# A change to a kernel

A Trainium2 kernel in raw Bass. Each change is traced through the code before it is run; then its result is given, and at the end why.

## The inputs

From the reference program:

~~~python
D_MODEL = 1024
BATCH = 1
SEQ = 512
DEPTH = 1
DEC_BATCH = 8
DEC_SEQ = 4
PAST_LEN = 4096
PAGE_SIZE = 128
S5_WIDTH = D_MODEL // 2
S5_GROUP = 16
S5_GROUPS = S5_WIDTH // S5_GROUP
S5_STATE = 64
CONV_WIDTH = D_MODEL // 2
CONV_K = 31
N_MEM = 256
XA_HEADS = 4
XA_HEAD_DIM = D_MODEL // 8
XA_WIDTH = XA_HEADS * XA_HEAD_DIM
N_BRANCH = 3
IN_WIDTH = S5_WIDTH + 2 * CONV_WIDTH + XA_WIDTH + N_BRANCH * D_MODEL
PEER_HEADS = 8
PEER_NKEYS = 128
PEER_N_EXPERTS = PEER_NKEYS * PEER_NKEYS
PEER_KEY_DIM = D_MODEL // 4
PEER_HALF = PEER_KEY_DIM // 2
PEER_TOPK = 16
PEER_BLOCK = 256
RMS_EPS = 1e-6
LN_EPS = 1e-5
kernel_name = 'hybrid_s5_conformer_memxattn_peer_step'
~~~

The reference program's inputs, by name, type and shape:

~~~text
x_prompt: float32 [1, 512, 1024]
x_sample: float32 [8, 4, 1024]
mem_prompt: float32 [1, 256, 1024]
state_ssm_re: float32 [1, 8, 32, 64]
state_ssm_im: float32 [1, 8, 32, 64]
state_conv: float32 [1, 8, 30, 512]
cache_mem_k: float32 [1, 8, 256, 4, 128]
cache_mem_v: float32 [1, 8, 256, 4, 128]
norm1_g: float32 [1, 1024]
w_in: float32 [1, 1024, 5120]
b_in: float32 [1, 5120]
s5_log_dt: float32 [1, 32]
s5_a_re: float32 [1, 32, 64]
s5_a_im: float32 [1, 32, 64]
s5_b_re: float32 [1, 32, 64, 16]
s5_b_im: float32 [1, 32, 64, 16]
s5_c_re: float32 [1, 32, 16, 64]
s5_c_im: float32 [1, 32, 16, 64]
s5_d: float32 [1, 32, 16]
s5_glu_w: float32 [1, 512, 512]
s5_glu_b: float32 [1, 512]
w_s5_proj: float32 [1, 512, 1024]
conv_dw_w: float32 [1, 31, 512]
conv_dw_b: float32 [1, 512]
conv_ln_g: float32 [1, 512]
conv_ln_b: float32 [1, 512]
w_conv_proj: float32 [1, 512, 1024]
mem_norm_g: float32 [1, 1024]
w_mem_k: float32 [1, 1024, 512]
w_mem_v: float32 [1, 1024, 512]
w_xa_proj: float32 [1, 512, 1024]
w_out: float32 [1, 1024, 1024]
norm2_g: float32 [1, 1024]
peer_w_q: float32 [1, 1024, 2048]
peer_sub_keys: float32 [1, 2, 128, 128]
peer_u: float32 [1, 16384, 1024]
peer_v: float32 [1, 16384, 1024]
final_norm_g: float32 [1024]
~~~

## The kernel

This version passes the check below. Parts that the changes do not touch are left out, as marked.

~~~python
from contextlib import ExitStack
import concourse.bass as bass
from concourse import mybir
F32 = mybir.dt.float32
I32 = mybir.dt.int32
U32 = mybir.dt.uint32
ALU = mybir.AluOpType
ACT = mybir.ActivationFunctionType
AX = mybir.AxisListType
P = 128
D = 1024
KD = D // P
HALF = 512 // P
SEQ, NB, NT = 512, 8, 4
# ... lines 15 to 25 left out
MEM = 256
PH = 8
TOPK = 16
TILES = SEQ // P
RMS_EPS, LN_EPS = 1e-6, 1e-5
PI = 3.141592653589793
TWO_PI_HI = 6.28125
# ... lines 33 to 38 stand in the diff
    COLS[_name] = (_at, _n)
    _at += _n
N_CONST = _at
N_S5 = 3 * G + 4 * G * CG
JOBS = (["ssm", "ssx"] + [f"k{c}" for c in range(4)] + ["v"]
        + [f"{a}{c}" for c in range(4) for a in ("ag", "ai")]
        + [f"u{c}" for c in range(4)]
# ... lines 46 to 53 left out
JOB_NUMBER = {n: i for i, n in enumerate(JOBS)}
GATE0 = len(JOBS)
_after = _after_jobs = GATE0 + 4 * LOOP_JOBS
TAIL = [f"o{c}" for c in range(8)] + ["ss2"] + [f"{a}{t}" for t in range(5) for a in ("xt", "ht")]
# ... lines 58 to 60 left out
ROUTE0 = _after + len(TAIL)
# ... lines 62 to 64 left out
WS = 6
# ... lines 66 to 71 left out
LOADED_BEFORE = {n: JOB_NUMBER["v" if LOADS[i - WS][0] == "v" else LOADS[i - WS]]
# ... lines 73 to 75 left out
def hybrid_step(nc, a, o):
    ctx = ExitStack()
    with ctx:
        def sem(name):
            return ctx.enter_context(nc.semaphore(name))
        arena = ctx.enter_context(nc.sbuf_tensor("arena", [P, 52992], F32))
        pairs = [ctx.enter_context(nc.psum_tensor(f"pair{i}", [P, 2, 512], F32)) for i in range(4)]
        ubuf = nc.dram_tensor("ubuf", [G * CG, TOK], F32, kind="Internal").ap()
        ybuf = nc.dram_tensor("ybuf", [G * CG, TOK], F32, kind="Internal").ap()
        def at(start, *shape):
            n = 1
            for x in shape:
                n *= x
            v = arena[:, start:start + n]
            names = "abcd"[:len(shape)]
            if len(shape) > 1:
                v = v.rearrange(f"p ({' '.join(names)}) -> p {' '.join(names)}",
                                **{x: s for x, s in zip(names[1:], shape[1:])})
            return v
        wring = at(0, WS, 1024)
# ... lines 96 to 106 left out
        Y = at(R + 14336 + 4160, G, NC)
        Ys = at(R + 14336 + 4160 + 2048, G, NB)
        h2T = at(R + 14336, KD, TOK)
        U = at(R + 22016, G, NC)
# ... lines 111 to 148 left out
        xbT = at(6144, KD, 5 * P)
        h2 = at(11264, 5, D)
# ... lines 151 to 157 left out
        xb = at(44320, 5, D)
        expert = at(49440, 5 * PH, TOPK).bitcast(U32)
        gate = at(50080, 5 * PH, TOPK)
# ... lines 161 to 165 left out
        idx_s = at(Q0 + 128, 32).bitcast(U32)
        gate_s = at(Q0 + 160, 32)
        fold = at(Q0 + 192, 32)
        esum, ers = at(Q0 + 224, 1), at(Q0 + 225, 1)
        fss, frs = at(Q0 + 226, 1), at(Q0 + 227, 1)
        iota16 = at(Q0 + 228, TOPK)
        qbuf = at(4096, 2, 5 * P)
        cand = at(5376, 16, 16)
        eq = at(5632, 16, 16)
        tv = at(5888, 2, TOPK)
        tif = at(5920, 2, TOPK)
        tiu = at(5952, 2, TOPK).bitcast(U32)
        cv = at(5984, TOPK)
        ciu = at(6000, TOPK).bitcast(U32)
        hlu = at(6016, 2, TOPK).bitcast(U32)
# ... lines 181 to 188 stand in the diff
            s = COLS[name][0] + i
            return const[:, s:s + n]
        consts_in, s5_in, x_in, mem_in, h0_in = (sem(n) for n in ("consts_in", "s5_in", "x_in", "mem_in", "h0_in"))
        w_in = [sem(f"w_in{i}") for i in range(WS)]
        full = [sem(f"full{i}") for i in range(4)]
        free = [sem(f"free{i}") for i in range(4)]
        made = sem("made")
        pool_step, dve_step, conv_step, scan_step, route_step = (sem(n) for n in (
            "pool_step", "dve_step", "conv_step", "scan_step", "route_step"))
        msq_ok, xsq_ok, rms_ok, m_ok, n_ok = (sem(n) for n in ("msq_ok", "xsq_ok", "rms_ok", "m_ok", "n_ok"))
        epad_ok, s5_scan_in = sem("epad_ok"), sem("s5_functions_ok")
        ain_zero, ain_ok, conv_out, mem_out, state_out = (sem(n) for n in (
            "ain_history_in", "ain_ok", "conv_out", "mem_out", "state_out"))
        t_zero, t_in = sem("t_zero"), sem("t_in")
        us_zero, ubuf_ok, u_ok, scan_ok, ybuf_ok, y_in = (sem(n) for n in (
            "us_zero", "ubuf_ok", "u_in_chunks", "scan_ok", "ybuf_ok", "y_in"))
        max_ok, p_ok = sem("max_ok"), sem("p_ok")
        cin = [sem(f"cache_in{i}") for i in range(3)]
        c_used = [sem(f"cache_used{i}") for i in range(3)]
        zz_ok, zg_ok, lnx_ok, lsq_ok, lr_ok, cact_ok = (sem(n) for n in (
# ... lines 209 to 215 stand in the diff
            "u_used", "v_used", "gel_ok", "w_ok", "idxv_ok", "diag_ok"))
        slot_free = sem("slot_free")
        acc_step, acc_ok, fsq_ok, fms_ok, frt_ok, yt_ok, yt_out = (sem(n) for n in (
            "acc_step", "acc_ok", "fsq_ok", "fms_ok", "frt_ok", "yt_ok", "yt_out"))
        block = ctx.enter_context(nc.Block())
        def pair(name):
            return pairs[JOB[name][0]]
        def filled(eng, name):
            p, n = JOB[name]
            eng.wait_ge(full[p], n + 1)
            return pairs[p]
        def emptied(eng, name):
            p, n = JOB[name]
# ... lines 229 to 234 stand in the diff
            return p[:, :, 0:HT]
        def halves(v):
            return v.rearrange("p (a b) -> p a b", a=2)
        def utq(j):
            v = ut[:, j, :]
            return (v[:, 0:SEQ].rearrange("p (j c) -> p j c", j=L),
                    v[:, SEQ:].rearrange("p (t b) -> p t b", t=NT))
        def finish_act(act, t, rows):
# ... lines 243 to 249 stand in the diff
        def _(sp):
            sp.dma_start(s5p, a["s5_pack"]).then_inc(s5_in, 16)
            sp.dma_start(memT, a["mem_t"]).then_inc(mem_in, 16)
            sp.dma_start(const, a["consts"]).then_inc(consts_in, 16)
            sp.dma_start(nT, a["x_t"]).then_inc(x_in, 16)
            def load(name, src, k=KD):
                s, n = LOAD[name]
                if n:
                    before = LOADED_BEFORE[name]
                    sp.wait_ge(full[before % 4], before // 4 + 1)
                sp.dma_start(wring[:, s, 0:k * P], src).then_inc(w_in[s], 16)
# ... lines 261 to 264 left out
            sp.dma_start(h0.rearrange("p a b c -> p (a b c)"), a["h0"]).then_inc(h0_in, 16)
            for j in range(4):
                load(f"ag{j}", a["w_in"][8 + j])
                load(f"ai{j}", a["w_in"][4 + j])
            for j in range(4):
                load(f"u{j}", a["w_in"][j])
# ... lines 271 to 273 left out
            for n in range(2 * NB):
                if n >= 3:
                    sp.wait_ge(c_used[n % 3], n // 3)
                src = a["cache_k"][n] if n < NB else a["cache_v"][n - NB]
                sp.dma_start(cring[:, n % 3, :], src).then_inc(cin[n % 3], 16)
            for j in range(4):
                load(f"glu{j}", a["glu_w"][j], HALF)
            with sp.Fori(0, 4) as i:
                for r in range(2):
                    for b in range(6):
                        n = WGATE0 + 6 * r + b
                        s = n % WS
                        job = GATE0 + 6 * r + b - 6
                        sp.wait_ge(full[job % 4], job // 4 + 1 + 3 * i)
                        if b < 3:
                            sp.dma_start(wring[:, s, :], a["w_in"][bass.ds(16 + 8 * b + r + 2 * i, 1)]
                                         .rearrange("a p n -> (a p) n")).then_inc(w_in[s], 16)
                        else:
                            sp.dma_start(wring[:, s, 0:512], a["proj"][b - 3][bass.ds(r + 2 * i, 1)]
                                         .rearrange("a p n -> (a p) n")).then_inc(w_in[s], 16)
            for j in range(8):
                load(f"o{j}", a["w_out"][j])
                if j == 3:
                    sp.wait_ge(zz_ok, 4)
                    sp.wait_ge(state_out, 32)
                    sp.dma_start(h2T, a["x_t"]).then_inc(x2_in, 16)
            for b in range(4):
                before = JOB_NUMBER[f"o{b + 2}"]
                sp.wait_ge(full[before % 4], before // 4 + 1)
# ... lines 303 to 314 stand in the diff
                rows = P if t < TILES else NB * NT
                sp.dma_start(o["y"][t * P:t * P + rows, :], ytile[0:rows, :]).then_inc(yt_out, 16)
            sp.wait_ge(yt_out, 16 * (TILES + 1))
            sp.wait_ge(conv_out, 16 * (1 + HALF))
            sp.wait_ge(mem_out, 32)
            sp.wait_ge(state_out, 32)
        def loads_before_route(s):
            return (WROUTE0 - s + WS - 1) // WS
        @block.gpsimd
        def _(pool):
# ... lines 325 to 383 left out
            def gather_u(n, par):
                pool.wait_ge(routed, n + 1)
                for j in range(TOPK):
                    first = isinstance(n, int) and n == 0 and j < RING
                    if not first:
                        pool.wait_ge(u_used, TOPK * n + (j - RING + 1))
                        pool.sem_inc(slot_free, 1)
                    pool.indirect_dma_start(uring[:, j % RING, :], None, a["peer_u"],
                                            bass.IndirectOffsetOnAxis(ap=idx_u[:, par, j:j + 1], axis=0)
                                            ).then_inc(u_in[j % RING], 16)
            def gather_v(n, par):
                pool.wait_ge(idxv_ok, n + 1)
                for j in range(TOPK):
                    first = isinstance(n, int) and n == 0 and j < RING
                    if not first:
                        pool.wait_ge(v_used, TOPK * n + (j - RING + 1))
                        pool.sem_inc(slot_free, 1)
                    pool.indirect_dma_start(vring[:, j % RING, :], None, a["peer_v"],
                                            bass.IndirectOffsetOnAxis(ap=idx_v[:, par, j:j + 1], axis=0)
# ... lines 403 to 430 stand in the diff
                                        bass.IndirectOffsetOnAxis(ap=idx_s[:, j:j + 1], axis=0)
                                        ).then_inc(v_in[j % RING], 16)
        @block.tensor
        def _(pe):
            def begin(name):
                p, n = JOB[name]
                if n:
                    pe.wait_ge(free[p], n)
                return pairs[p]
            def loaded(name):
                s, n = LOAD[name]
                pe.wait_ge(w_in[s], 16 * (n + 1))
                return wring[:, s, :].rearrange("p (k m) -> p k m", m=P)
            def product(ps, w, rhs, k, step=True):
                for j in range(k):
                    for h in range(2):
                        mm = pe.matmul(ps[:, h, 0:HT], w[:, j, :], rhs[:, j, h * HT:(h + 1) * HT],
                                       start=(j == 0), stop=(j == k - 1))
                return mm
            def weighted(name, rhs, k=KD):
                w = loaded(name)
                ps = begin(name)
                product(ps, w, rhs, k).then_inc(full[JOB[name][0]], 1)
# ... lines 454 to 458 left out
            mm.then_inc(full[0], 1)
# ... lines 460 to 465 left out
            mm.then_inc(full[1], 1)
            pe.wait_ge(m_ok, KD)
            for j in range(4):
# ... lines 469 to 472 left out
                mm.then_inc(full[JOB[f"k{j}"][0]], 1)
# ... lines 474 to 480 left out
            mm.then_inc(full[JOB["v"][0]], 1)
            pe.wait_ge(n_ok, KD)
# ... lines 483 to 493 left out
            mm.then_inc(full[JOB["T"][0]], 1)
            for b in range(4):
# ... lines 496 to 498 left out
                mm.then_inc(full[JOB[f"ET{b}"][0]], 1)
# ... lines 500 to 502 left out
            for e in range(2):
                for h in range(2):
# ... lines 505 to 508 left out
                    mm.then_inc(full[JOB[f"z{e}{h}"][0]], 1)
            for j in range(4):
                weighted(f"q{j}", nT)
            def channel_sums(name, src):
# ... lines 513 to 519 left out
                mm.then_inc(full[JOB[name][0]], 1)
# ... lines 521 to 564 left out
            mm.then_inc(full[JOB["ys"][0]], 1)
# ... lines 566 to 568 left out
            mm.then_inc(full[JOB["zs"][0]], 1)
            pe.wait_ge(scan_ok, 1)
            for h in range(2):
# ... lines 572 to 576 left out
                mm.then_inc(full[JOB[f"y{h}"][0]], 1)
# ... lines 578 to 588 left out
            mm.then_inc(full[JOB["ss_s"][0]], 1)
            pe.wait_ge(full[JOB["ss_s"][0]], JOB["ss_s"][1] + 1)
# ... lines 591 to 595 left out
            mm.then_inc(full[JOB["ss_t"][0]], 1)
# ... lines 597 to 600 left out
            mm.then_inc(full[JOB["ss_p"][0]], 1)
# ... lines 602 to 614 left out
            mm.then_inc(full[JOB["ss_o"][0]], 1)
# ... lines 616 to 622 left out
            with pe.Fori(0, 4) as i:
                for r in range(2):
                    for b in range(6):
                        job, ld = GATE0 + 6 * r + b, WGATE0 + 6 * r + b
                        p, s = job % 4, ld % WS
                        pe.wait_ge(w_in[s], 16 * (ld // WS + 1) + 32 * i)
                        pe.wait_ge(free[p], job // 4 + 3 * i)
                        w = wring[:, s, :].rearrange("p (k m) -> p k m", m=P)
                        mm = product(pairs[p], w, nT if b < 3 else (zg, cact, qT)[b - 3], KD if b < 3 else HALF)
                        mm.then_inc(full[p], 1)
            pe.wait_ge(merged_ok, 2 * KD)
# ... lines 634 to 636 left out
            for k in range(KD):
                pe.wait_ge(h2sq_ok, k + 1)
                for h in range(2):
                    mm = pe.matmul(ps[:, h, 0:HT], ones, h2sq[:, k, h * HT:(h + 1) * HT],
                                   start=(k == 0), stop=(k == KD - 1))
            mm.then_inc(full[JOB["ss2"][0]], 1)
            pe.wait_ge(xbT_ok, KD)
            for t in range(TILES + 1):
                ps = flat(begin(f"xt{t}"), 1024)
                for k in range(KD):
                    mm = pe.transpose(ps[:, k * P:(k + 1) * P], xbT[:, k, t * P:(t + 1) * P], ident)
                mm.then_inc(full[JOB[f"xt{t}"][0]], 1)
                ps = flat(begin(f"ht{t}"), 1024)
                rows = P if t < TILES else NB * NT
                for k in range(KD):
# ... lines 652 to 680 stand in the diff
                    for h in range(2):
                        mm = pe.matmul(pairs[par][:, h, :], diag[:, j % RING, :],
# ... lines 683 to 697 stand in the diff
                for h in range(2):
                    mm = pe.matmul(pairs[0][0:32, h, :], diag[:, j % RING, 0:32],
                                   vring[:, j % RING, h * 512:(h + 1) * 512], start=(j == 0), stop=(j == 31))
                mm.then_inc(v_used, 1)
        @block.scalar
        def _(act):
            act.wait_ge(mem_in, 16)
            for k in range(KD):
                act.activation(msq[:, k, :], memT[:, k, :], ACT.Square).then_inc(msq_ok, 1)
            act.wait_ge(x_in, 16)
            for k in range(KD):
                act.activation(xsq[:, k, :], nT[:, k, :], ACT.Square).then_inc(xsq_ok, 1)
# ... lines 710 to 725 left out
            act.activation(vm.rearrange("p a b -> p (a b)"), flat(ps, 1024), ACT.Copy).then_inc(drained("v"), 1)
# ... lines 727 to 769 left out
            for j in range(HALF):
# ... lines 771 to 774 left out
                act.activation(lsq[:, j, :], cact[:, j, :], ACT.Square).then_inc(lsq_ok, 1)
            scale = float(P) ** -0.5
            for t in range(TILES):
                ps = flat(filled(act, f"as{t}"), 1024).rearrange("p (h m) -> p h m", h=HEADS)
                act.wait_ge(max_ok, t + 1)
                for h in range(HEADS):
                    ins = act.activation(Pm[:, h, :], ps[:, h, :], ACT.Exp, bias=nmx[:, h:h + 1], scale=scale,
                                         accum_out=asum[:, h:h + 1])
                ins.then_inc(drained(f"as{t}"), 1)
# ... lines 784 to 818 left out
            with act.Fori(0, 4) as i:
                for r in range(2):
                    for b in range(3):
                        job = GATE0 + 6 * r + b
                        act.wait_ge(full[job % 4], job // 4 + 1 + 3 * i)
                        act.wait_ge(merged_ok, 2 * r + 4 * i)
                        act.activation(halves(gsg[:, r, b, :]), two(pairs[job % 4]), ACT.Sigmoid,
                                       bias=const[:, bass.ds(16 + 8 * b + r + 2 * i, 1)]
                                       ).then_inc(free[job % 4], 1)
            for k in range(KD):
                emptied(act, f"o{k}")
                act.activation(h2sq[:, k, :], h2T[:, k, :], ACT.Square).then_inc(h2sq_ok, 1)
            emptied(act, "ss2")
            act.activation(h2r, h2r, ACT.Sqrt).then_inc(h2r_ok, 1)
            for t in range(TILES + 1):
                ps = filled(act, f"xt{t}")
                act.activation(xb[:, t, :], flat(ps, 1024), ACT.Copy).then_inc(drained(f"xt{t}"), 1)
# ... lines 836 to 847 stand in the diff
                                       ps[:, 1, SEQ - HT:HT].unsqueeze(1).to_broadcast([P, 3, 32]),
# ... lines 849 to 855 stand in the diff
                act.wait_ge(cdiff, n + 1)
                act.activation(ce, cv, ACT.Exp, accum_out=esum).then_inc(cexp, 1)
            def gelu_of(n, par):
                act.wait_ge(u_used, TOPK * n + TOPK)
                act.activation(gel[:, par, :], dots[:, par, :], ACT.Gelu).then_inc(gel_ok, 1)
            def diags(n, lo, hi):
                for j in range(lo, hi):
                    if not (isinstance(n, int) and n == 0 and j < RING):
                        act.wait_ge(v_used, TOPK * n + (j - RING + 1))
# ... lines 865 to 911 stand in the diff
        @block.vector
        def _(dve):
            steps = [0]
            def link(ins):
                steps[0] += 1
                ins.then_inc(dve_step, 1)
                dve.wait_ge(dve_step, steps[0])
            tt, ts, stt = dve.tensor_tensor, dve.tensor_scalar, dve.scalar_tensor_tensor
# ... lines 920 to 997 left out
            ts(mr, ps[:, 0, 0:MEM], 1.0 / D, RMS_EPS, ALU.mult, ALU.add).then_inc(free[0], 1)
# ... lines 999 to 1001 left out
            for k in range(KD):
                stt(memT[:, k, :], memT[:, k, :], c("gm", k), mr, ALU.mult, ALU.mult).then_inc(m_ok, 1)
            ps = filled(dve, "ssx")
            ts(halves(xr), two(ps), 1.0 / D, RMS_EPS, ALU.mult, ALU.add).then_inc(free[1], 1)
# ... lines 1006 to 1060 left out
            for j in range(HALF):
                ins = stt(halves(cact[:, j, :]), two(ps), -1.0 / 512, halves(cact[:, j, :]), ALU.mult, ALU.add)
# ... lines 1063 to 1066 left out
            for t in range(TILES):
# ... lines 1068 to 1073 left out
                if t == 0:
                    ps = filled(dve, "lnv")
                    ts(halves(lrs), two(ps), 1.0 / 512, LN_EPS, ALU.mult, ALU.add).then_inc(drained("lnv"), 1)
                    dve.wait_ge(lr_ok, 1)
                    link(dve.reciprocal(lrs, lrs))
                    for j in range(HALF):
                        stt(cact[:, j, :], cact[:, j, :], c("lg", j), lrs, ALU.mult, ALU.mult).then_inc(lnx_ok, 1)
# ... lines 1081 to 1086 left out
            with dve.Fori(0, NC // 4) as i:
                for r in range(4):
# ... lines 1089 to 1092 left out
                    for e in range(2):
                        ins = tt(dve_t[:, 1, e * G:(e + 1) * G],
                                 flatZ[:, (1 - e) * G:(2 - e) * G, bass.ds(4 * i + r, 1)]
                                 .rearrange("p a b -> p (a b)"), B8[:, e, :], ALU.mult)
                    ins.then_inc(scan_step, 1)
                    dve.wait_ge(scan_step, n + 1 + per * i)
                    tt(dve_t[:, 0, :], dve_t[:, 0, :], dve_t[:, 1, :], ALU.add).then_inc(scan_step, 1)
                    dve.wait_ge(scan_step, n + 2 + per * i)
                    tt(dst, dst, dve_t[:, 0, :], ALU.add).then_inc(scan_step, 1)
# ... lines 1102 to 1104 left out
            for g in range(G):
                ins = stt(Ys[:, g, :], Us[:, g, :], c("d", g), ps[:, 0, NB * g:NB * (g + 1)], ALU.mult, ALU.add)
            ins.then_inc(drained("ys"), 1)
# ... lines 1108 to 1115 left out
            for h in range(2):
                ps = flat(filled(dve, f"y{h}"), 1024).rearrange("p (g n) -> p g n", g=16)
                for g in range(16):
                    ins = stt(Y[:, 16 * h + g, :], U[:, 16 * h + g, :], c("d", 16 * h + g), ps[:, g, :],
                              ALU.mult, ALU.add)
                ins.then_inc(drained(f"y{h}"), 1)
# ... lines 1122 to 1127 left out
            for j in range(HALF):
                p, n = JOB[f"glu{j}"]
                dve.wait_ge(free[p], n + 1)
                tt(zg[:, j, :], zg[:, j, :], zz[:, j, :], ALU.mult).then_inc(zg_ok, 1)
            mflat = merged.rearrange("p k t -> p (k t)")
            with dve.Fori(0, 4) as i:
                for r in range(2):
                    dst = mflat[:, bass.ds((2 * i + r) * TOK, TOK)]
                    for b in range(3):
                        gj, job = GATE0 + 6 * r + b, GATE0 + 6 * r + 3 + b
                        dve.wait_ge(free[gj % 4], gj // 4 + 1 + 3 * i)
                        dve.wait_ge(full[job % 4], job // 4 + 1 + 3 * i)
                        tt(halves(gtmp if b else dst), halves(gsg[:, r, b, :]), two(pairs[job % 4]), ALU.mult
                           ).then_inc(free[job % 4], 1)
                        dve.wait_ge(free[job % 4], job // 4 + 1 + 3 * i)
                        if b:
                            tt(dst, dst, gtmp, ALU.add).then_inc(merged_ok, 1)
                            dve.wait_ge(merged_ok, 2 * r + b + 4 * i)
            dve.wait_ge(x2_in, 16)
            for j in range(8):
                ps = filled(dve, f"o{j}")
                tt(halves(h2T[:, j, :]), two(ps), halves(h2T[:, j, :]), ALU.add).then_inc(drained(f"o{j}"), 1)
            ps = filled(dve, "ss2")
            ts(halves(h2r), two(ps), 1.0 / D, RMS_EPS, ALU.mult, ALU.add).then_inc(drained("ss2"), 1)
            dve.wait_ge(h2r_ok, 1)
            link(dve.reciprocal(h2r, h2r))
            for k in range(KD):
                link(stt(xbT[:, k, 0:TOK], h2T[:, k, :], c("g2", k), h2r, ALU.mult, ALU.mult))
                dve.tensor_copy(xbT[:, k, TOK:].rearrange("p (r t) -> p r t", r=3),
                                xbT[:, k, SEQ:TOK].unsqueeze(1).to_broadcast([P, 3, 32])).then_inc(xbT_ok, 1)
            dve.wait_ge(iota_ok, 1)
            dve.wait_ge(state_out, 32)
            link(dve.tensor_copy(iota16, iota16.bitcast(I32)))
            link(tt(fold, ident[:, 0:32], ident[:, 32:64], ALU.add))
            link(tt(fold, fold, ident[:, 64:96], ALU.add))
# ... lines 1163 to 1169 stand in the diff
                    ins.then_inc(route_step, 1)
# ... lines 1171 to 1178 stand in the diff
                    v = sw[:, s, :]
                    step(dve.max(tv[:, s, 0:8], v))
                    step(dve.max_index(tiu[:, s, 0:8], tv[:, s, 0:8], v))
                    step(dve.match_replace(v, tv[:, s, 0:8], v, NEG))
                    step(dve.max(tv[:, s, 8:16], v))
                    step(dve.max_index(tiu[:, s, 8:16], tv[:, s, 8:16], v))
                step(tt(cand, tv[:, 0, :].unsqueeze(2).to_broadcast([P, 16, 16]),
                        tv[:, 1, :].unsqueeze(1).to_broadcast([P, 16, 16]), ALU.add))
                cf = cand.rearrange("p a b -> p (a b)")
                step(dve.max(cv[:, 0:8], cf))
                step(dve.max_index(ciu[:, 0:8], cv[:, 0:8], cf))
                step(dve.match_replace(cf, cv[:, 0:8], cf, NEG))
                step(dve.max(cv[:, 8:16], cf))
                step(dve.max_index(ciu[:, 8:16], cv[:, 8:16], cf))
                step(ts(hlu[:, 0, :], ciu, 4, None, ALU.logical_shift_right))
                step(ts(hlu[:, 1, :], ciu, 15, None, ALU.bitwise_and))
                step(dve.tensor_copy(hlf, hlu))
# ... lines 1196 to 1202 stand in the diff
                    step(tt(eq, eq, tif[:, s, :].unsqueeze(1).to_broadcast([P, 16, 16]), ALU.mult))
# ... lines 1204 to 1210 stand in the diff
                    dve.tensor_copy(idx_u[:, par, :], i12[:, 0, :]).then_inc(routed, 1)
                    dve.wait_ge(routed, n + 1)
            def dot(n, par, x):
                for j in range(TOPK):
                    dve.wait_ge(u_in[j % RING], 32 * n + 16 * (j // RING + 1))
                    u = uring[:, j % RING, :]
                    dve.tensor_tensor_reduce(u, u, x, 1.0, 0.0, ALU.mult, ALU.add, dots[:, par, j:j + 1]
                                             ).then_inc(u_used, 1)
            def weigh(n, par):
                dve.wait_ge(gel_ok, n + 1)
                w = gatf[:, bass.ds(n * TOPK, TOPK)]
# ... lines 1222 to 1304 stand in the diff
def kernel(x_prompt, x_sample, mem_prompt, state_ssm_re, state_ssm_im, state_conv,
           cache_mem_k, cache_mem_v, norm1_g, w_in, b_in, s5_log_dt, s5_a_re, s5_a_im,
           s5_b_re, s5_b_im, s5_c_re, s5_c_im, s5_d, s5_glu_w, s5_glu_b, w_s5_proj,
           conv_dw_w, conv_dw_b, conv_ln_g, conv_ln_b, w_conv_proj, mem_norm_g,
           w_mem_k, w_mem_v, w_xa_proj, w_out, norm2_g, peer_w_q, peer_sub_keys,
           peer_u, peer_v, final_norm_g):
# ... lines 1311 to 1322 left out
    x = np.concatenate([np.asarray(x_prompt)[0], np.asarray(x_sample).reshape(NB * NT, D)], 0)
    conv_w = np.asarray(conv_dw_w)[0].T.reshape(HALF, P, TAPS).transpose(1, 0, 2).reshape(P, HALF * TAPS)
    keys = np.asarray(peer_sub_keys)[0].transpose(2, 0, 1).reshape(P, 2 * P)
# ... lines 1326 to 1357 left out
    y, sp, ss, cp, cs, mk, mv = (np.asarray(got[f"out_{k}"]) for k, _ in OUTS)
    def rows(v):
# ... lines 1360 to 1367 left out
~~~

## The check

Each version is built for the chip and then run in the instruction-level simulator with its race detector on. The run must end, and the outputs must be finite and agree with the reference within bounds. A version can fail by a data race, a semaphore race, a deadlock, NaN or inf, wrong values, a read of memory that it has not written, or a refusal by the build. The simulator fills memory that was never written with NaN and refuses most reads of bytes that still belong to an earlier tile.

## Change 1, to the kernel above

~~~diff
--- before.py
+++ after.py
@@ -33,6 +33,7 @@
 TWO_PI_LO = 2 * PI - TWO_PI_HI
 NEG = -3.0e38
 RING = 8
+LAG = 2
 COLS, _at = {}, 0
 for _name, _n in (("b_in", 40), ("g1", 8), ("gm", 8), ("g2", 8), ("glu_b", 4), ("cw", 4 * TAPS),
                   ("cb", 4), ("lg", 4), ("lb", 4), ("d", G), ("keys", 256)):
@@ -181,8 +182,6 @@
         hlf = at(6048, 2, TOPK)
         i12 = at(6080, 2, TOPK)
         ce = at(6112, TOPK)
-        xbcur = at(6144, D)
-        acc = at(7168, D)
         ytile = at(8192, D)
         gf = at(9216, D)
         def c(name, i=0, n=1):
@@ -209,7 +208,7 @@
             "zz_ok", "zg_ok", "lnx_ok", "lsq_ok", "lr_ok", "cact_ok"))
         merged_ok, x2_in, h2sq_ok, h2r_ok, xbT_ok, gf_in, iota_ok = (sem(n) for n in (
             "merged_ok", "x2_in", "h2sq_ok", "h2r_ok", "xbT_ok", "gf_in", "iota_ok"))
-        routed, cdiff, cexp, xload = (sem(n) for n in ("routed", "cdiff", "cexp", "xload"))
+        routed, samples_routed, cdiff, cexp = (sem(n) for n in ("routed", "samples_routed", "cdiff", "cexp"))
         u_in = [sem(f"u_in{i}") for i in range(RING)]
         v_in = [sem(f"v_in{i}") for i in range(RING)]
         u_used, v_used, gel_ok, w_ok, idxv_ok, diag_ok = (sem(n) for n in (
@@ -229,6 +228,9 @@
             eng.wait_ge(free[p], n + 1)
         def drained(name):
             return free[JOB[name][0]]
+        def head_job(head, b):
+            p = 2 + b % 2
+            return p, (ROUTE0 - p + 3) // 4 + b // 2 + 2 * head
         def flat(p, n=TOK):
             return p.rearrange("p a b -> p (a b)")[:, 0:n]
         def two(p):
@@ -243,7 +245,7 @@
             act.wait_ge(acc_ok, t + 1)
             if t:
                 act.wait_ge(yt_out, 16 * t)
-            act.activation(ytile[0:rows, :], acc[0:rows, :], ACT.Square, accum_out=fss[0:rows, :]).then_inc(fsq_ok, 1)
+            act.activation(ytile[0:rows, :], h2[0:rows, t, :], ACT.Square, accum_out=fss[0:rows, :]).then_inc(fsq_ok, 1)
             act.wait_ge(fms_ok, t + 1)
             act.activation(frs[0:rows, :], frs[0:rows, :], ACT.Sqrt).then_inc(frt_ok, 1)
         @block.sync
@@ -303,12 +305,12 @@
                 sp.dma_start(wring[:, b, :], a["peer_q"][b]).then_inc(w_in[b], 16)
             with sp.Fori(1, 4) as i:
                 for b in range(4):
-                    job = ROUTE0 + 4 * (b // 2) + b % 2 - 8
-                    sp.wait_ge(full[job % 4], job // 4 + 1 + 2 * i)
+                    p, n = head_job(2 * i + b // 2 - 2, b % 2)
+                    sp.wait_ge(full[p], n + 1)
                     sp.dma_start(wring[:, b, :], a["peer_q"][bass.ds(4 * i + b, 1)]
                                  .rearrange("a p n -> (a p) n")).then_inc(w_in[b], 16)
-            job = ROUTE0 + 31
-            sp.wait_ge(full[job % 4], job // 4 + 1)
+            p, n = head_job(PH - 1, 1)
+            sp.wait_ge(full[p], n + 1)
             sp.dma_start(gf, a["final_g"].partition_broadcast(P)).then_inc(gf_in, 16)
             for t in range(TILES + 1):
                 sp.wait_ge(yt_ok, t + 1)
@@ -403,28 +405,22 @@
                                             ).then_inc(v_in[j % RING], 16)
             gather_u(0, 0)
             gather_u(1, 1)
-            with pool.Fori(1, 4) as i:
-                gather_u(2 * i, 0)
-                gather_u(2 * i + 1, 1)
-            gather_u(8, 0)
-            gather_v(0, 0)
-            gather_u(9, 1)
-            gather_v(1, 1)
-            with pool.Fori(5, 16) as i:
-                gather_u(2 * i, 0)
-                gather_v(2 * i - PH, 0)
-                gather_u(2 * i + 1, 1)
-                gather_v(2 * i + 1 - PH, 1)
-            with pool.Fori(12, 16) as i:
-                gather_v(2 * i, 0)
-                gather_v(2 * i + 1, 1)
+            for n in range(2):
+                gather_u(n + LAG, n)
+                gather_v(n, n)
+            with pool.Fori(2, TILES * PH // 2) as i:
+                for r in range(2):
+                    gather_u(2 * i + r, r)
+                    gather_v(2 * i + r - LAG, r)
             n = TOPK * TILES * PH
-            pool.wait_ge(routed, TILES * PH + 3)
+            pool.wait_ge(samples_routed, 1)
             for j in range(32):
                 pool.wait_ge(u_used, n + j - RING + 1)
                 pool.indirect_dma_start(uring[:, j % RING, :], None, a["peer_u"],
                                         bass.IndirectOffsetOnAxis(ap=idx_s[:, j:j + 1], axis=0)
                                         ).then_inc(u_in[j % RING], 16)
+            for r in range(2):
+                gather_v(TILES * PH - LAG + r, r)
             for j in range(32):
                 pool.wait_ge(v_used, n + j - RING + 1)
                 pool.indirect_dma_start(vring[:, j % RING, :], None, a["peer_v"],
@@ -652,29 +648,27 @@
                     mm = pe.transpose(ps[0:rows, k * P:(k + 1) * P], h2T[:, k, t * P:t * P + rows], ident)
                 mm.then_inc(full[JOB[f"ht{t}"][0]], 1)
             keys = c("keys", 0, 256).rearrange("p (s k) -> p s k", s=2)
-            with pe.Fori(0, 4) as i:
-                for r in range(2):
-                    for b in range(4):
-                        job = ROUTE0 + 4 * r + b
-                        p = job % 4
-                        pe.wait_ge(free[p], job // 4 + 2 * i)
-                        if b < 2:
-                            s = 2 * r + b
-                            pe.wait_ge(w_in[s], 16 * (loads_before_route(s) + 1) + 16 * i)
-                            w = wring[:, s, :].rearrange("p (k m) -> p k m", m=P)
-                            mm = product(pairs[p], w, xbT, KD)
-                            mm.then_inc(full[p], 1)
-                        else:
-                            qj = job - 2
-                            pe.wait_ge(free[qj % 4], qj // 4 + 1 + 2 * i)
-                            for t in range(TILES + 1):
-                                mm = pe.matmul(flat(pairs[p], 640)[:, t * P:(t + 1) * P],
-                                               qbuf[:, b - 2, t * P:(t + 1) * P], keys[:, b - 2, :],
-                                               start=True, stop=True)
-                            mm.then_inc(full[p], 1)
+            def head_products(i, r):
+                for b in range(4):
+                    p, n = head_job(2 * i + r, b)
+                    pe.wait_ge(free[p], n)
+                    if b < 2:
+                        s = 2 * r + b
+                        pe.wait_ge(w_in[s], 16 * (loads_before_route(s) + 1) + 16 * i)
+                        w = wring[:, s, :].rearrange("p (k m) -> p k m", m=P)
+                        mm = product(pairs[p], w, xbT, KD)
+                        mm.then_inc(full[p], 1)
+                    else:
+                        pq, n = head_job(2 * i + r, b - 2)
+                        pe.wait_ge(free[pq], n + 1)
+                        for t in range(TILES + 1):
+                            mm = pe.matmul(flat(pairs[p], 640)[:, t * P:(t + 1) * P],
+                                           qbuf[:, b - 2, t * P:(t + 1) * P], keys[:, b - 2, :],
+                                           start=True, stop=True)
+                        mm.then_inc(full[p], 1)
             def sum_v(n, par):
                 if not (isinstance(n, int) and n < 2):
-                    pe.wait_ge(acc_step, n)
+                    pe.wait_ge(acc_step, n - 1)
                 for j in range(TOPK):
                     pe.wait_ge(v_in[j % RING], 32 * n + 16 * (j // RING + 1))
                     pe.wait_ge(diag_ok, TOPK * n + j + 1)
@@ -683,15 +677,23 @@
                                        vring[:, j % RING, h * 512:(h + 1) * 512],
                                        start=(j == 0), stop=(j == TOPK - 1))
                     mm.then_inc(v_used, 1)
-            for p in range(4):
-                pe.wait_ge(free[p], (ROUTE0 + 32 - p + 3) // 4)
+            for head in range(4):
+                head_products(head // 2, head % 2)
+            for p in range(2):
+                pe.wait_ge(free[p], (ROUTE0 - p + 3) // 4)
             sum_v(0, 0)
+            head_products(2, 0)
             sum_v(1, 1)
-            with pe.Fori(1, 16) as i:
+            head_products(2, 1)
+            sum_v(2, 0)
+            head_products(3, 0)
+            sum_v(3, 1)
+            head_products(3, 1)
+            with pe.Fori(2, TILES * PH // 2) as i:
                 sum_v(2 * i, 0)
                 sum_v(2 * i + 1, 1)
             n = TOPK * TILES * PH
-            pe.wait_ge(acc_step, TILES * PH)
+            pe.wait_ge(acc_step, TILES * PH - 1)
             for j in range(32):
                 pe.wait_ge(v_in[j % RING], 16 * (2 * TILES * PH + j // RING + 1))
                 pe.wait_ge(diag_ok, n + j + 1)
@@ -836,12 +838,11 @@
                 ps = filled(act, f"ht{t}")
                 rows = P if t < TILES else NB * NT
                 act.activation(h2[0:rows, t, :], flat(ps, 1024)[0:rows, :], ACT.Copy).then_inc(drained(f"ht{t}"), 1)
-            def queries(i, r):
+            def queries(head):
                 for b in range(4):
-                    job = ROUTE0 + 4 * r + b
-                    p = job % 4
+                    p, n = head_job(head, b)
                     ps = pairs[p]
-                    act.wait_ge(full[p], job // 4 + 1 + 2 * i)
+                    act.wait_ge(full[p], n + 1)
                     if b < 2:
                         act.activation(halves(qbuf[:, b, 0:TOK]), two(ps), ACT.Copy)
                         act.activation(qbuf[:, b, TOK:].rearrange("p (r t) -> p r t", r=3),
@@ -849,7 +850,7 @@
                                        ACT.Copy).then_inc(free[p], 1)
                     else:
                         v = sc.rearrange("p (t h) s k -> p t h s k", t=5)
-                        act.activation(v[:, :, bass.ds(2 * i + r, 1), b - 2, :].rearrange("p t h k -> p t (h k)"),
+                        act.activation(v[:, :, head, b - 2, :],
                                        flat(ps, 640).rearrange("p (t k) -> p t k", t=5),
                                        ACT.Copy).then_inc(free[p], 1)
             def exp_of(n):
@@ -865,47 +866,44 @@
                     act.activation(diag[:, j % RING, :], ident, ACT.Copy,
                                    scale=gate.rearrange("p a b -> p (a b)")[:, bass.ds(TOPK * n + j, 1)]
                                    ).then_inc(diag_ok, 1)
+            def step(n, r, first, count=1, head=None):
+                lagging = not (isinstance(n, int) and n < LAG)
+                if lagging:
+                    act.wait_ge(w_ok, n - LAG + 1)
+                    diags(n - LAG, 0, RING)
+                if head is not None:
+                    queries(head)
+                gelu_of(n, r)
+                for x in range(count):
+                    exp_of(first + x)
+                if lagging:
+                    diags(n - LAG, RING, TOPK)
+            for n in range(LAG):
+                queries(n)
+                exp_of(n)
+            for n in range(PH):
+                step(n, n % 2, n + LAG, head=n + LAG if n + LAG < PH else None)
+            for t, first, count in ((1, lambda n: n + LAG, 1), (2, lambda n: 2 * n + LAG - 2 * PH, 2),
+                                    (3, lambda n: n + LAG + PH, 1)):
+                for r in range(2):
+                    step(PH * t + r, r, first(PH * t + r), count)
+                finish_act(act, t - 1, P)
+                with act.Fori(4 * t + 1, 4 * t + 4 - (t == 3)) as i:
+                    for r in range(2):
+                        step(2 * i + r, r, first(2 * i + r), count)
             for r in range(2):
-                queries(0, r)
-                exp_of(r)
-            with act.Fori(1, 4) as i:
-                for r in range(2):
-                    queries(i, r)
-                    gelu_of(2 * i + r - 2, r)
-                    exp_of(2 * i + r)
-            for r in range(2):
-                gelu_of(PH - 2 + r, r)
-                exp_of(PH + r)
-            for t in range(1, TILES):
-                def step(n, r):
-                    act.wait_ge(w_ok, n - PH + 1)
-                    diags(n - PH, 0, RING)
-                    gelu_of(n, r)
-                    exp_of(n + 2)
-                    diags(n - PH, RING, TOPK)
-                if t == 1:
-                    step(PH, 0)
-                    step(PH + 1, 1)
-                with act.Fori(4 * t + (t == 1), 4 * t + 4) as i:
-                    step(2 * i, 0)
-                    step(2 * i + 1, 1)
-                finish_act(act, t - 1, P)
-            with act.Fori(12, 15) as i:
-                for r in range(2):
-                    act.wait_ge(w_ok, 2 * i + r + 1)
-                    diags(2 * i + r, 0, RING)
-                    exp_of(2 * i + r + 10)
-                    diags(2 * i + r, RING, TOPK)
-            act.wait_ge(w_ok, TILES * PH)
-            diags(30, 0, TOPK)
-            diags(31, 0, TOPK)
-            finish_act(act, TILES - 1, P)
+                step(TILES * PH - LAG + r, r, 0, 0)
+            diags(30, 0, RING)
             n = TOPK * TILES * PH
             act.wait_ge(u_used, n + 32)
             act.activation(gel.rearrange("p a b -> p (a b)"), dots.rearrange("p a b -> p (a b)"), ACT.Gelu
                            ).then_inc(gel_ok, 1)
+            diags(30, RING, TOPK)
+            diags(31, 0, TOPK)
             act.wait_ge(w_ok, TILES * PH + 1)
             for j in range(32):
+                if j == RING:
+                    finish_act(act, TILES - 1, P)
                 act.wait_ge(v_used, n + j - RING + 1)
                 act.activation(diag[:, j % RING, 0:32], fold, ACT.Copy, scale=gate_s[:, j:j + 1]).then_inc(diag_ok, 1)
             finish_act(act, TILES, NB * NT)
@@ -1163,7 +1161,7 @@
             link(tt(fold, fold, ident[:, 96:128], ALU.add))
             scf = sc.rearrange("p n s k -> p (n s k)")
             expf, gatf = expert.rearrange("p n k -> p (n k)"), gate.rearrange("p n k -> p (n k)")
-            def route(n, par, head=None, stage=True):
+            def route(n, par, nth, head=None, stage=True):
                 local = [0]
                 def step(ins):
                     local[0] += 1
@@ -1171,8 +1169,8 @@
                     dve.wait_ge(route_step, local[0])
                 if head is not None:
                     for b in (2, 3):
-                        job = ROUTE0 + 4 * head + b
-                        dve.wait_ge(free[job % 4], job // 4 + 1)
+                        p, before = head_job(head, b)
+                        dve.wait_ge(free[p], before + 1)
                 dve.sem_clear(route_step)
                 step(dve.tensor_copy(sw.rearrange("p s k -> p (s k)"), scf[:, bass.ds(n * 2 * P, 2 * P)]))
                 for s in range(2):
@@ -1196,7 +1194,7 @@
                 step(dve.tensor_copy(tif, tiu))
                 step(dve.tensor_copy(i12[:, 0, 0:1], cv[:, 0:1]))
                 ts(cv, cv, i12[:, 0, 0:1], None, ALU.subtract).then_inc(cdiff, 1)
-                dve.wait_ge(cdiff, n + 1)
+                dve.wait_ge(cdiff, nth + 1)
                 for s in range(2):
                     step(tt(eq, hlf[:, s, :].unsqueeze(2).to_broadcast([P, 16, 16]),
                             iota16.unsqueeze(1).to_broadcast([P, 16, 16]), ALU.is_equal))
@@ -1204,7 +1202,7 @@
                     step(dve.tensor_reduce(i12[:, s, :], eq, AX.X, ALU.add))
                 step(stt(i12[:, 0, :], i12[:, 0, :], 128.0, i12[:, 1, :], ALU.mult, ALU.add))
                 step(dve.tensor_copy(expf[:, bass.ds(n * TOPK, TOPK)], i12[:, 0, :]))
-                dve.wait_ge(cexp, n + 1)
+                dve.wait_ge(cexp, nth + 1)
                 step(dve.reciprocal(ers, esum))
                 step(ts(gatf[:, bass.ds(n * TOPK, TOPK)], ce, ers, None, ALU.mult))
                 if stage:
@@ -1222,83 +1220,72 @@
                 tt(w, w, gel[:, par, :], ALU.mult).then_inc(w_ok, 1)
             def stage_v(n, par):
                 dve.tensor_copy(idx_v[:, par, :], expf[:, bass.ds(n * TOPK, TOPK)]).then_inc(idxv_ok, 1)
-            def add_v(n, par):
-                dve.wait_ge(acc_step, n + 1)
+            def add_v(n, par, t):
+                if not (isinstance(n, int) and n == 0):
+                    dve.wait_ge(acc_step, n)
                 dve.wait_ge(v_used, TOPK * n + TOPK)
-                tt(acc, acc, flat(pairs[par], 1024), ALU.add).then_inc(acc_step, 1)
+                tt(h2[:, t, :], h2[:, t, :], flat(pairs[par], 1024), ALU.add).then_inc(acc_step, 1)
             def finish(t, rows):
-                dve.wait_ge(acc_step, min(PH * (t + 1), PH * TILES + 1) + 1)
+                dve.wait_ge(acc_step, min(PH * (t + 1), PH * TILES + 1))
                 dve.sem_inc(acc_ok, 1)
                 dve.wait_ge(fsq_ok, t + 1)
                 ts(frs[0:rows, :], fss[0:rows, :], 1.0 / D, RMS_EPS, ALU.mult, ALU.add).then_inc(fms_ok, 1)
                 dve.wait_ge(frt_ok, t + 1)
                 link(dve.reciprocal(frs[0:rows, :], frs[0:rows, :]))
-                stt(ytile[0:rows, :], acc[0:rows, :], frs[0:rows, 0:1], gf[0:rows, :], ALU.mult, ALU.mult
+                stt(ytile[0:rows, :], h2[0:rows, t, :], frs[0:rows, 0:1], gf[0:rows, :], ALU.mult, ALU.mult
                     ).then_inc(yt_ok, 1)
             for t in range(TILES + 1):
                 emptied(dve, f"ht{t}")
-            route(0, 0, 0)
-            route(1, 1, 1)
-            for i in range(3):
+            for n in range(LAG):
+                route(n, n, n, n)
+            def step(n, r, t, t_lag, nth=None, head=None, sample=None):
+                dot(n, r, xb[:, t, :])
+                if nth is not None:
+                    route(n + LAG, r, nth, head)
+                weigh(n, r)
+                if sample is not None:
+                    route(sample, r, nth + 1, stage=False)
+                if not (isinstance(n, int) and n < LAG):
+                    add_v(n - LAG, r, t_lag)
+                stage_v(n, r)
+            for n in range(PH):
+                step(n, n % 2, 0, 0, n + LAG, n + LAG if n + LAG < PH else None)
+            dve.wait_ge(gf_in, 16)
+            for t, nth, sample in ((1, lambda n: n + LAG, lambda n: None),
+                                   (2, lambda n: 2 * n + LAG - 2 * PH, lambda n: n + 2 * PH),
+                                   (3, lambda n: n + LAG + PH, lambda n: None)):
                 for r in range(2):
-                    dot(2 * i + r, r, xb[:, 0, :])
-                    route(2 * i + r + 2, r, 2 * i + r + 2)
-                    weigh(2 * i + r, r)
-            for r in range(2):
-                dot(6 + r, r, xb[:, 0, :])
-                route(8 + r, r)
-                weigh(6 + r, r)
-            dve.wait_ge(gf_in, 16)
-            dve.wait_ge(w_ok, PH)
-            stage_v(0, 0)
-            stage_v(1, 1)
-            for t in range(1, TILES):
-                if t > 1:
-                    dve.wait_ge(yt_ok, t - 1)
-                ins = dve.tensor_copy(acc, h2[:, t - 1, :])
-                if t == 1:
-                    ins.then_inc(acc_step, 1)
-                dve.tensor_copy(xbcur, xb[:, t, :]).then_inc(xload, 1)
-                dve.wait_ge(xload, t)
-                with dve.Fori(4 * t, 4 * t + 4) as i:
+                    n = PH * t + r
+                    step(n, r, t, t - 1, nth(n), None, sample(n))
+                finish(t - 1, P)
+                with dve.Fori(4 * t + 1, 4 * t + 4 - (t == 3)) as i:
                     for r in range(2):
                         n = 2 * i + r
-                        dot(n, r, xbcur)
-                        route(n + 2, r)
-                        weigh(n, r)
-                        add_v(n - PH, r)
-                        stage_v(n - PH + 2, r)
-                finish(t - 1, P)
-            dve.wait_ge(yt_ok, TILES - 1)
-            dve.tensor_copy(acc, h2[:, TILES - 1, :]).then_inc(xload, 1)
-            dve.wait_ge(xload, TILES)
-            with dve.Fori(12, 15) as i:
-                for r in range(2):
-                    n = 2 * i + r
-                    route(n + 10, r, stage=False)
-                    add_v(n, r)
-                    stage_v(n + 2, r)
-            ef = expf[:, TILES * PH * TOPK:].rearrange("p (j q) -> p j q", q=4)
-            gq = gatf[:, TILES * PH * TOPK:].rearrange("p (j q) -> p j q", q=4)
-            for q in range(4):
-                rows = slice(32 * q, 32 * q + 32)
-                dve.tensor_copy(idx_s[rows, :], ef[rows, :, q])
-                ins = dve.tensor_copy(gate_s[rows, :], gq[rows, :, q])
-            ins.then_inc(routed, 1)
-            dve.wait_ge(routed, TILES * PH + 3)
-            add_v(30, 0)
-            add_v(31, 1)
-            finish(TILES - 1, P)
+                        step(n, r, t, t, nth(n), None, sample(n))
+                if t == 2:
+                    ef = expf[:, TILES * PH * TOPK:].rearrange("p (j q) -> p j q", q=4)
+                    gq = gatf[:, TILES * PH * TOPK:].rearrange("p (j q) -> p j q", q=4)
+                    for q in range(4):
+                        rows = slice(32 * q, 32 * q + 32)
+                        dve.tensor_copy(idx_s[rows, :], ef[rows, :, q])
+                        ins = dve.tensor_copy(gate_s[rows, :], gq[rows, :, q])
+                    ins.then_inc(samples_routed, 1)
+            for r in range(2):
+                step(TILES * PH - LAG + r, r, TILES - 1, TILES - 1)
             for j in range(32):
                 dve.wait_ge(u_in[j % RING], 16 * (2 * TILES * PH + j // RING + 1))
                 u = uring[:, j % RING, :]
                 dve.tensor_tensor_reduce(u, u, xb[:, TILES, :], 1.0, 0.0, ALU.mult, ALU.add,
                                          dots.rearrange("p a b -> p (a b)")[:, j:j + 1]).then_inc(u_used, 1)
             dve.wait_ge(gel_ok, TILES * PH + 1)
+            dve.wait_ge(samples_routed, 1)
             tt(gate_s, gate_s, gel.rearrange("p a b -> p (a b)"), ALU.mult).then_inc(w_ok, 1)
+            for r in range(2):
+                add_v(TILES * PH - LAG + r, r, TILES - 1)
+            finish(TILES - 1, P)
             dve.wait_ge(v_used, TOPK * TILES * PH + 32)
+            tt(h2[0:32, TILES, :], h2[0:32, TILES, :], flat(pairs[0], 1024)[0:32, :], ALU.add).then_inc(acc_step, 1)
             dve.wait_ge(yt_ok, TILES)
-            tt(acc[0:32, :], h2[0:32, TILES, :], flat(pairs[0], 1024)[0:32, :], ALU.add).then_inc(acc_step, 1)
             finish(TILES, NB * NT)
 OUTS = (("y", (TOK, D)), ("ssm_p", (P, G)), ("ssm_s", (P, G, NB)), ("conv_p", (P, HALF, PAD)),
         ("conv_s", (P, HALF, NB, PAD)), ("mem_k", (P, HEADS, MEM)), ("mem_v", (P, 2, 512)))
~~~

### Trace

1. Hunks in order.
 - Constants: `LAG = 2`.
 - Layout: `xbcur` (6144) and `acc` (7168) go.
 - Semaphores: `xload` goes, `samples_routed` comes.
 - `head_job(head, b)` maps every routing product to `pairs[2]` or `pairs[3]`.
 - `finish_act` squares `h2[:, t, :]`.
 - SP: `peer_q` reloads and the `gf` load wait through `head_job`.
 - Pool: `gather_v` follows `gather_u` at distance 2. Sample gathers wait on `samples_routed`.
 - PE: `head_products` replaces the loop. Heads 0 to 3 come first, and heads 4 to 7 are interleaved with `sum_v(0)` to `sum_v(3)`. The `acc_step` thresholds drop by one.
 - ACT: `queries(head)` and a new `step`, with `diags` split around queries, Gelu and Exp.
 - DVE: `route` takes `nth`, `add_v` accumulates into `h2`, new `step`, reordered tail.

2. `head_job` counts. Let B = `(ROUTE0 - 2 + 3) // 4`, the number of earlier jobs on pair 2. Head 0 uses indices B (b=0) and B+1 (b=2); head 3 uses B+6 and B+7; head 4 uses B+8 and B+9. Pair 3 is alike with its own base. The PE waits `free[p] >= n` before each product and waits for the query's drain, `free[pq] >= n + 1`, before the score product. For b=2 both thresholds are B+1+2*head. The numbering is consistent.

3. `qbuf` reuse. ACT overwrites `qbuf[:, 0]` for head h+1 after `full[2] >= B+2h+3`. The PE issued that product after head h's score product, and it waited for that score's drain at `free[2] >= B+2h+2`. The old reads are finished. Closed.

4. SP. For i=1, b=3, `head_job(1, 1)` gives pair 3, second head: the product that read ring slot 3, since `s = 2 * r + b`. For i=3, b=0 it is head 4. `gf` spans 9216 to 10239, inside `xbT` (6144 to 11263). Its wait is `head_job(PH - 1, 1)`, the last query product of head 7. Score products read `qbuf` and `keys`, and the Trainium skill's TensorE page says matmuls complete in program order. All `xbT` reads are therefore over. Closed.

5. Accumulation in `h2`. `add_v(0)` needs ACT's copies into `h2`; the loop `emptied(dve, f"ht{t}")` precedes it. Later adds wait `acc_step >= n`, the previous add. `sum_v(n)` waits `acc_step >= n - 1`: for n=2 that is one add, `add_v(0)`, which read `pairs[0]`. Removing the initial copy's increment accounts for the changed constant. Closed.

6. Route staging on DVE. `route(0)` and `route(1)` come first, then step n routes n+2: `routed` reaches 3 at step 0. `idx_u[:, 0]` is rewritten by `route(2)` only after `dot(0)` has waited on every `u_in` completion. `dots[:, 0]` is rewritten at `dot(2)`, after `weigh(0)` waited `gel_ok >= 1`. Closed for the first trips.

7. Pool's first trips. `gather_u(0)`, `gather_u(1)`, `gather_u(2)`, `gather_v(0)`. The ninth transfer of `gather_u(2)` waits `u_used >= 33`, the first product of `dot(2)`. DVE reaches `dot(2)` after steps 0 and 1, which contain no `add_v` because `n < LAG`. `idxv_ok >= 1` comes from `stage_v(0, 0)` in step 0. Pool alone can therefore reach `gather_v(0)` and issue its first eight transfers. The ninth waits `v_used >= 1`.

8. Question: can the PE's new order of sums and head products meet ACT's order? ACT issues:
 - `queries(0)`, `exp_of(0)`, `queries(1)`, `exp_of(1)`;
 - step(0): `queries(2)`, `gelu_of(0)`, `exp_of(2)`;
 - step(1): `queries(3)`, `gelu_of(1)`, `exp_of(3)`;
 - step(2): `lagging` is true. `act.wait_ge(w_ok, 1)`, `diags(0, 0, RING)`, then, with `head=n + LAG` = 4 < 8, `queries(4)`, then `gelu_of(2)`, `exp_of(4)` and last `diags(0, RING, TOPK)`.
 The waits up to step(1) are met: PE produces heads 0 to 3 before any sum, and SP reloads slots 0 to 3 once heads 0 and 1 are multiplied. `w_ok >= 1` comes from `weigh(0, 0)`. After `diags(0, 0, RING)`, `diag_ok` is 8, since `RING = 8`.

9. PE at the same place. `for head in range(4)` issues heads 0 to 3, then waits on `free[0]` and `free[1]`, then `sum_v(0, 0)`, and only afterwards `head_products(2, 0)`, which is head 4. In `sum_v(0, 0)` the loop has `pe.wait_ge(diag_ok, TOPK * n + j + 1)`:
 - j=0: needs 1, met;
 - j=7: needs 8, met;
 - j=8: needs 9.
 The ninth increment can only come from ACT's `diags(0, RING, TOPK)`, which stands behind `queries(4)`.

10. ACT at `queries(4)`, b=0: `act.wait_ge(full[p], n + 1)` with p=2, n=B+8, so it needs `full[2] >= B+9`. Jobs before routing give B. Heads 0 to 3 give two each on pair 2, so `full[2]` is B+8. The ninth is the `mm.then_inc(full[p], 1)` of head 4's first query product, behind `sum_v(0, 0)`. `sum_v` increments `v_used`, not `full`.

11. Can another increment break the cycle? `diag_ok` is raised only in `diags` and in the sample loop at ACT's end, both later in ACT's stream. Both engines' instructions wait in stream order, and the only reordering the Trainium skill grants TensorE is the early weight load, not a later matmul passing a blocked one. PE waits for ACT's ninth diagonal; ACT waits for PE's head 4. The cycle holds on every schedule.

12. Effect elsewhere. DVE finishes step(1), which routes head 3, then in step(2) completes `dot(2)` and enters `route(4, 0, 4, 4)`. Its `free` wait for head 4's scores never passes. Pool stops at the ninth `gather_v(0)` or shortly after, at `v_used >= 9` at most. No engine can release the pair.

13. Something met earlier? `v[:, :, head, b - 2, :]` has shape [P, 5, 128], matching its source; the head is now a Python integer. `vring` is now filled while `xbT` and the weight ring are still in use, but its address is left out, so an overlap cannot be decided. PSUM work is separated: sums on pairs 0 and 1, heads on 2 and 3. The sample head count `nth` for t=2 starts at `2*16 + 2 - 16` = 18, continuing after head 17's count 17. That code is never reached.

14. Weighing. The cycle of steps 8 to 10 rests on printed lines with exact counts: `diag_ok` stuck at 8 against 9, `full[2]` stuck at B+8 against B+9. It occurs at the first lagging step. A race through the unseen `vring` placement is only possible. The forecast is that the kernel hangs with PE in `sum_v(0, 0)` at j=8 and ACT in `queries(4)`.

Verdict before the run: it deadlocks (chance of passing: 3 in 100).

### Result

The version deadlocked.

~~~text
DeadlockException: Deadlock detected!
simulate(): machine quiescent with 25 timeline(s) still parked — deadlock:
  core 0 I-11230: parked on SemWait { wait: SyncWait { sync_type: semaphore, id: 113, ant_name: Some("full2"), wait_mode: sem_ge_reg, wait_value: None, wait_reg: Some("SP_tmp_278") }, receive_overhead_ns: 0 }
  core 0 I-3545: parked on SemWait { wait: SyncWait { sync_type: semaphore, id: 191, ant_name: Some("diag_ok"), wait_mode: sem_ge_imm, wait_value: Some(9), wait_reg: None }, receive_overhead_ns: 29 }
  core 0 I-4707: parked on SemWait { wait: SyncWait { sync_type: semaphore, id: 113, ant_name: Some("full2"), wait_mode: sem_ge_imm, wait_value: Some(40), wait_reg: None }, receive_overhead_ns: 8 }
[cut]
~~~

## Trying a fix

Steps 8 to 11 found this. The message shows PE parked on `diag_ok` at 9 and ACT on `full2` at 40, which is B+9 with B = 31; SP's `full2` wait follows from them, and the rest is cut. PE must issue each head before the sum that ACT's `queries` precedes.

~~~diff
--- before.py
+++ after.py
@@ -678,16 +678,15 @@
                                        start=(j == 0), stop=(j == TOPK - 1))
                     mm.then_inc(v_used, 1)
-            for head in range(4):
+            for head in range(5):
                 head_products(head // 2, head % 2)
             for p in range(2):
                 pe.wait_ge(free[p], (ROUTE0 - p + 3) // 4)
             sum_v(0, 0)
-            head_products(2, 0)
+            head_products(2, 1)
             sum_v(1, 1)
-            head_products(2, 1)
+            head_products(3, 0)
             sum_v(2, 0)
-            head_products(3, 0)
+            head_products(3, 1)
             sum_v(3, 1)
-            head_products(3, 1)
             with pe.Fori(2, TILES * PH // 2) as i:
                 sum_v(2 * i, 0)
~~~

Head 4 now precedes `sum_v(0, 0)`, so `queries(4)` drains and ACT reaches the upper diagonals. Head 5 follows `sum_v(0, 0)`, whose diagonals ACT issues before `queries(5)`; heads 6 and 7 are alike. Counts on pairs 2 and 3 keep their order. The tail's `diags(30, 0, RING)` relies on `u_used` for `weigh(30)`, and `vring` has an unprinted address; either could hide a race, but a pass is more likely. Chance of passing: 77 in 100.

The patched version passed the check.

The run confirms that the patched order ends with accepted outputs and no race reported; the patched version was not run on a chip. It cures the cycle. ACT's split of `diags` and the interleaving of heads 5 to 7 with sums stay. Given up is starting `sum_v(n)` before head n+4's score products are issued, for n = 0 to 3. Nothing printed needs the same repair elsewhere.

## Why change 1 failed

The deciding rule comes from the code: two in-order streams must not each hold, behind its own wait, the increment that the other waits for. Before the change PE ran all heads before any sum, and ACT all queries before any diagonal. A chip would hang too: the Trainium skill gives ScalarE strict FIFO and lets TensorE pull only weight loads ahead, and the skipped work is not such a load.

The trace in hindsight. Steps 8 to 10 decided it. Step 12 is false in "Pool stops at the ninth `gather_v(0)` or shortly after, at `v_used >= 9` at most". Eight sum terms give `v_used` 8, and the sixteenth transfer needs only 15-8+1 = 8, so `gather_v(0)` is issued whole. `gather_u(3)` then stops at its ninth transfer, which needs `u_used >= 49` against 48. The hang is unaffected. Step 13 mislabels a count: at t=2, 18 belongs to `route` of head 18, and the first sample route takes `nth + 1`, which is 19. Step 13's doubt about where `vring` lies rests on left-out lines; the patched version does not touch it, and the passing run raised no fault there in the simulator.

To carry over. When a change interleaves two kinds of work on one engine, write its order beside the partner engine's order and check, at each overlapping trip, that the two engines never both stop at waits whose increments stand behind each other's wait, especially where a ring-sized prefix is split from the rest.
